# A change to a kernel

A Trainium2 kernel in raw Bass. Each change is traced through the code before it is run; then its result is given, and at the end why.

## The inputs

From the reference program:

~~~python
D_MODEL = 1024
BATCH = 1
SEQ = 256
DEPTH = 2
HGRN_HEADS = 4
HGRN_HEAD_DIM = 128
HGRN_WIDTH = HGRN_HEADS * HGRN_HEAD_DIM
HGRN_CHUNK = 64
SB_HEADS = 8
SB_HEAD_DIM = 64
SB_WIDTH = SB_HEADS * SB_HEAD_DIM
SB_BLOCK = 128
FFN_DIM = 3584
N_EXPERTS = 8
TOP_K = 2
RMS_EPS = 1e-6
IN_WIDTH = 4 * HGRN_WIDTH + 3 * SB_WIDTH + 2 * D_MODEL
GRID_W = 64
CTX_LEN = 256
HEAD_DIM = 64
MIX_WIDTH = D_MODEL
GROUP_WIDTH = MIX_WIDTH // 2
N_Q_HEADS = GROUP_WIDTH // HEAD_DIM
N_KV_HEADS = N_Q_HEADS // 4
KV_WIDTH = N_KV_HEADS * HEAD_DIM
HYENA_WIDTH = GROUP_WIDTH
HYENA_ORDER = 2
HYENA_SHORT_CONV = 3
HYENA_EMB = 33
HYENA_HIDDEN = 64
HYENA_DECAY_TARGET = 1e-2
HYENA_SHORT_DECAY_PCT = 0.3
HYENA_LONG_DECAY_PCT = 1.5
Q_BLOCK = 128
WINDOW = 128
NA_ROWS = 8
NA_COLS = 16
ROPE_THETA = 10000.0
EPS = 1e-6
NEG_INF = -1e30
N_EVEN = (DEPTH + 1) // 2
N_ODD = DEPTH // 2
EVEN_SPLITS = (GROUP_WIDTH, KV_WIDTH, KV_WIDTH, (HYENA_ORDER + 1) * HYENA_WIDTH, GROUP_WIDTH, HYENA_WIDTH)
def setup_inputs(seed=0):
    out = dict(first_inputs(seed))
    for name, value in second_inputs(seed + 1).items():
        if name != "x":
            out[name + "_2"] = value
    return out
def setup_inputs(seed=0):
    import zlib
    import numpy as np
    out = dict(_drawn_inputs(seed))
    spreads = {}
    factors = {'hgrn_lb_logits': 2.962,
     'hgrn_out_norm': 2.982,
     'glob_q_norm_2': 8.0,
     'glob_k_norm_2': 8.0,
     'hy_conv_b_2': 2.693,
     'win_q_norm_2': 8.0,
     'win_k_norm_2': 8.0,
     'win_sink_2': 8.0,
     'nat_q_norm_2': 8.0,
     'nat_k_norm_2': 8.0,
     'nat_rpb_2': 38.292}
    for name, (base, spread) in spreads.items():
        noise = np.random.default_rng([zlib.crc32(name.encode()), seed]).standard_normal(out[name].shape)
        drawn = base * np.exp(spread * noise) if base else spread * noise
        out[name] = jnp.asarray(drawn.astype(out[name].dtype))
    for name, factor in factors.items():
        out[name] = (out[name] * factor).astype(out[name].dtype)
    return out
~~~

## The kernel

This version passes the check below. Parts that the changes do not touch are left out, as marked.

~~~python
from contextlib import ExitStack
import numpy as np
import concourse.bass as bass
from concourse import mybir
F32 = mybir.dt.float32
F32R = mybir.dt.float32r
BF16 = mybir.dt.bfloat16
I32 = mybir.dt.int32
ACT = mybir.ActivationFunctionType
ALU = mybir.AluOpType
AX = mybir.AxisListType
P = 128
D = 1024
KD = D // P
S = 256
F = 3584
E = 8
PW = 2048
RING = 6
# ... lines 20 to 44 left out
 K_LOW) = np.cumsum([0, 128, 128, 128, 128, 128, 128, 128, 128, 896, 128, 256, 256, 512, 256]).tolist()
# ... lines 46 to 48 left out
S_MIX, S_FFN, S_FIN, S_NG, S_ON, S_LB, S_QK, S_CW, S_CB, S_SINK, S_ADA, S_ROUT, S_COND, S_HYP = np.cumsum(
    [0, 16, 16, 8, 16, 2, 8, 6, 36, 12, 8, 48, 64, 16]).tolist()
S_N = S_HYP + 3
def constants():
# ... lines 53 to 77 left out
    low = (np.arange(8)[None, :] < np.arange(8)[:, None]) * 1.0
# ... lines 79 to 98 left out
def two_blocks(nc, panels, x_in, ctx_in, consts_in, small_in, dft_in, decay_in, pos_in, w1_in, w2_in, w3_in,
               skip_in, rpb_in, out):
    stack = ExitStack()
    with stack:
        def sb(name, words, parts=P, dt=F32):
            return stack.enter_context(nc.sbuf_tensor(name, [parts, words], dt))
        sems = {}
        def sem(name):
            if name not in sems:
                sems[name] = stack.enter_context(nc.semaphore(name))
            return sems[name]
        seen = {}
        def nth(eng, name, k=1):
            key = (eng.engine, name)
            seen[key] = seen.get(key, 0) + k
            return seen[key]
        ring = sb("ring", RING * PW)
# ... lines 116 to 126 left out
        arena = sb("arena", 9728)
# ... lines 128 to 136 left out
        rt = sb("rt", 400)
        zrow = sb("zrow", 640, dt=BF16)
        ps = stack.enter_context(nc.psum_tensor("ps", [P, 8, 512], F32))
# ... lines 140 to 171 left out
        def moe_high(p, a, b):
            s = p % RING
            return M_high[:, s * PW + a:s * PW + b]
# ... lines 175 to 180 left out
        h3 = hT[:, :].rearrange("p (k n) -> p k n", k=KD)
# ... lines 182 to 200 left out
        def K(at, n=P):
            return cst[:, at:at + n]
        def bank(b, n=1):
            return ps[:, b:b + n, :].rearrange("p b n -> p (b n)")
# ... lines 205 to 212 left out
        def attention_units(layer):
            us = []
            def gqa(c, half, qt, stream, kind):
                r = slice(half * 64, half * 64 + 64)
                first = 0 if stream == 0 else 2
                us.append(dict(
                    half=half, keys=512 if stream == 0 else 256, kind=kind,
# ... lines 220 to 226 left out
            def neighbour(h, qt):
                half, c = h % 2, h // 2
                r = slice(half * 64, half * 64 + 64)
                us.append(dict(
                    half=half, keys=512, kind="neighbour",
# ... lines 232 to 264 left out
        hN = yT[:, 0:2048]
        yS = yT[:, 2048:3072]
        G = arena[:, 6144:8448]
        SEL = arena[:, 4096:6144]
        SELW = arena[:, 6144:8192]
        crowded = stack.enter_context(nc.sbuf_tensor("crowded", [1, 1], I32))
        block = stack.enter_context(nc.Block())
        LANDED = [sem(f"panel_landed_{s}") for s in range(RING)]
# ... lines 273 to 277 left out
        def _(sp):
            def load(p, s):
                sp.dma_start(ring[:, s * PW:(s + 1) * PW], panels[bass.ds(p, 1), :, :].rearrange("a p n -> p (a n)")) \
                  .then_inc(LANDED[s], 16)
# ... lines 282 to 305 left out
        def _(pe):
            at = [0]
            def mm(o, w, m, start, stop, skip=False):
                return nc.tensor.matmul(o, w, m, start=start, stop=stop, skip_group_check=skip)
            def landed(p, rounds=0):
                pe.wait_ge(LANDED[p % RING], 16 * (p // RING + 1) + rounds * 16)
# ... lines 312 to 357 left out
            def project1(layer):
# ... lines 359 to 361 left out
                for i in range(IN1):
# ... lines 363 to 365 left out
                    high = proj_high(i)
                    W = lambda a, b: (high[:, a:b], wide_low(q, a, b))
# ... lines 368 to 404 left out
            def hgrn():
                q = arena[:, 0:1024]
                kk = arena[:, 1024:2048]
                X = [arena[:, 5120:6144], arena[:, 6144:7168]]
# ... lines 409 to 448 left out
            def stick(layer):
                def L(g):
# ... lines 451 to 474 left out
                def stick_out(g):
                    W = arena[:, g * 3072 + 1536:(g + 1) * 3072]
# ... lines 477 to 523 left out
            def every_expert(p0):
                hb = [arena[:, 1024:1536], arena[:, 1536:2048]]
                def up(p, f, r):
                    landed(p, r)
                    landed(p + 1, r)
                    for j in range(2):
                        for m in range(2):
                            for k in range(KD):
                                a = (k % 4) * 512 + j * 256 + m * P
                                last = mm(bank(2 * j + f % 2)[:, m * 256:m * 256 + S], slot(p + k // 4, a, a + P),
                                          h3[:, k, 0:S], k == 0, k == KD - 1)
                                if j == 1 and m == 1 and k % 4 == 3:
                                    last.then_inc(DONE, 1)
                def down(p, f, r, count):
                    landed(p, r)
                    pe.wait_ge(sem("hidden_ready"), count)
                    for k in range(2):
                        for m in range(KD):
                            last = mm(bank(4 + m // 2)[:, (m % 2) * S:(m % 2 + 1) * S],
                                      slot(p, k * D + m * P, k * D + (m + 1) * P),
                                      hb[f % 2][:, k * S:(k + 1) * S], False, True, True)
                    last.then_inc(DONE, 1)
                def steps(e):
                    er = e * (FFN // RING)
                    pe.wait_ge(sem("accumulators_free"), e + accs[0])
                    for b in range(4):
                        zero(4 + b)
                    with pe.Fori(0, FSTEP // 2 - 1) as i:
                        up(p0 + 2, 1, er + i)
                        down(p0 + 4, 0, er + i, e * FSTEP + i * 2 + 1)
                        up(p0 + 5, 0, er + i)
# ... lines 555 to 560 stand in the diff
                    up(p0 + 41, 0, e * (FFN // RING))
                    down(p0 + 43, 1, e * (FFN // RING), e * FSTEP + FSTEP)
                steps(E - 1)
# ... lines 564 to 566 left out
            def dense_layer(p0):
# ... lines 568 to 574 left out
                def down(p, f):
                    for k in range(2):
                        a = (f % 2) * 512 + k * S
                        for m in range(KD):
                            last = mm3(bank(4 + m // 2)[:, (m % 2) * S:(m % 2 + 1) * S],
                                       W(p, k * D + m * P, k * D + (m + 1) * P),
                                       (hid_high[:, a:a + S], hid_low[:, a:a + S]), False, True, True)
                    last.then_inc(DONE, 1)
                def conditioning(p, n):
                    o = bank(2)[0:4, (n % 2) * S:(n % 2 + 1) * S]
                    for k in range(KD):
                        high, low = W(p, k * S, (k + 1) * S)
                        mm(o, cond_parts[:, 4 * k:4 * k + 4], high, k == 0, False)
                        last = mm(o, cond_parts[:, 4 * k:4 * k + 4], low, False, k == KD - 1)
                    last.then_inc(DONE, 1)
                def conditioning_turn(j):
                    pe.wait_ge(sem("ada_rows_copied"), j + 1)
                    for c in range(4):
                        last = nc.tensor.transpose(bank(3)[:, (4 * j + c) * 4:(4 * j + c) * 4 + 4],
                                                   ada_rows(j)[:, c * P:(c + 1) * P], cst[0:4, K_ID:K_ID + 4])
# ... lines 595 to 604 left out
                for i, (kind, n) in enumerate(DENSE):
# ... lines 606 to 612 left out
                    elif kind == "up":
# ... lines 614 to 616 left out
                        if n == 0:
                            pe.wait_ge(sem("accumulators_free"), 1)
# ... lines 619 to 627 left out
                        conditioning(p, n)
                    else:
                        pe.wait_ge(sem("hidden_split"), n + 1)
# ... lines 631 to 670 stand in the diff
                    for j in js:
                        if 4 * ex + j > 1:
                            pe.wait_ge(sem("rows_added"), 4 * ex + j - 1)
                        for m in range(2):
                            c = 2 * j + m
                            last = mm(bank(6 + j % 2)[:, m * S:(m + 1) * S], yS[:, c * P:(c + 1) * P],
                                      G[:, (ex + 1) * S:(ex + 2) * S], True, True)
                        last.then_inc(sem("rows_spread"), 1)
# ... lines 679 to 691 stand in the diff
                    for k in range(first, first + 4):
                        a = (k % 4) * 512
                        x = (xe_high(ex)[:, k * P:(k + 1) * P], xe_low(ex)[:, k * P:(k + 1) * P])
                        w = moe_high(p0 + p, a, a + 512), wide_low(p0 + p, a, a + 512)
                        last = mm3(bank(s % 2), x, w, k == 0, k == KD - 1)
                    last.then_inc(DONE, 1)
                def turn(s, i):
                    pe.wait_ge(sem("moe_hidden"), i * 2 + (s + 1))
                    for k in range(2):
                        last = nc.tensor.transpose(bank(2 + s % 2)[:, k * P:(k + 1) * P],
                                                   hd[s % 2][:, k * P:(k + 1) * P], K(K_ID))
                    last.then_inc(sem("moe_turned"), 1)
                def down(s, i):
# ... lines 705 to 707 left out
                    for k in range(2):
                        a = (s % 2) * 512 + k * P
                        for n in range(2):
                            b = k * D + n * 512
                            last = mm3(bank(4 + n), (hid_high[:, a:a + P], hid_low[:, a:a + P]),
                                       (moe_high(p0 + p, b, b + 512), wide_low(p0 + p, b, b + 512)),
                                       False, True, True)
                    last.then_inc(DONE, 1)
                def step(ex, f, i=0):
                    s = ex * FSTEP + f
                    if f == 0:
# ... lines 719 to 724 stand in the diff
                    if f == 1 and ex:
                        pe.wait_ge(sem("rows_copied"), ex)
                        scatter(ex - 1, (0, 1))
                    if f == 2 and ex:
                        scatter(ex - 1, (2, 3))
                    up(ex, s, 4, i)
                    if f == 1:
                        zero(4)
# ... lines 733 to 739 stand in the diff
                    with pe.Fori(0, 5) as i:
                        step(ex, 3, i)
                        step(ex, 4, i)
# ... lines 743 to 749 left out
            pe.wait_ge(sem("accumulators_free"), 1)
# ... lines 751 to 767 left out
            def hyena_filters():
# ... lines 769 to 776 left out
                def energy(o):
# ... lines 778 to 780 left out
                    for j in range(4):
                        last = mm(bank(3), K(K_ONE), proj[:, 9216 + j * 512:9216 + (j + 1) * 512], j == 0, j == 3)
# ... lines 783 to 824 left out
            def project2(layer):
                chunks = qk_chunks(layer)
                squares, swaps = qk_turns(layer)
                def X(k, a, b):
# ... lines 829 to 1021 left out
        def _(act):
            chain = [0]
            def step(ins):
                chain[0] += 1
                ins.then_inc(sem("scalar_steps"), 1)
                act.wait_ge(sem("scalar_steps"), chain[0])
            def f(o, i, fn, **kw):
                return nc.scalar.activation(o, i, fn, **kw)
# ... lines 1030 to 1040 left out
            def square_both(j):
# ... lines 1042 to 1044 left out
                f(h3[:, c, S:512], c3[:, c, :], ACT.Square).then_inc(sem("pair_squared"), 1)
# ... lines 1046 to 1048 left out
            def wide_part(p):
                act.wait_ge(LANDED[p % RING], 16 * (p // RING + 1))
# ... lines 1051 to 1057 left out
            def proj_part(p0, i):
# ... lines 1059 to 1062 left out
                act.wait_ge(LANDED[q % RING], 16 * (q // RING + 1))
# ... lines 1064 to 1067 left out
            def project1(layer):
# ... lines 1069 to 1071 left out
                for k in range(KD):
                    act.wait_ge(sem("h_ready"), nth(act, "h_ready"))
                    f(h_parts[:, k, S:512], h3[:, k, 0:S], ACT.Copy).then_inc(sem("h_parts_high"), 1)
                proj_part(p0, 1)
                proj_part(p0, 2)
                for i in range(IN1):
# ... lines 1078 to 1100 left out
                    elif t == 8:
                        act.wait_ge(sem("level_scores_ready"), nth(act, "level_scores_ready", 9))
                        f(arena[:, 8192:8704], bank(4), ACT.Copy).then_inc(sem("cross_copied"), 1)
# ... lines 1104 to 1109 left out
                    elif t == 11:
                        act.wait_ge(sem("hgrn_done"), nth(act, "hgrn_done"))
                        f(y_parts[:, 0:4, S:512], y3[:, 0:4, 0:S], ACT.Copy).then_inc(sem("y_parts_high"), 1)
# ... lines 1113 to 1167 left out
            def stick():
                def y_high(g):
                    act.wait_ge(sem("stick_o_ready"), nth(act, "stick_o_ready"))
                    f(y_parts[:, 4 + 2 * g:6 + 2 * g, S:512], bank(4).rearrange("p (c n) -> p c n", c=2),
                      ACT.Copy).then_inc(sem("y_parts_high"), 1)
                def stick_log(g):
                    L = arena[:, g * 3072:g * 3072 + 1536]
                    act.wait_ge(sem("stick_z_ready"), nth(act, "stick_z_ready"))
                    step(f(L.rearrange("p (h t) -> p h t", h=4), ps[:, 0:4, 0:384], ACT.Abs))
                    step(f(L, L, ACT.Exp, scale=-1.0))
                    f(L, L, ACT.Ln, bias=ones1).then_inc(sem("stick_log_ready"), 1)
                def stick_exp(g):
                    W = arena[:, g * 3072 + 1536:(g + 1) * 3072]
# ... lines 1181 to 1183 left out
            def every_expert(p0):
                sg = [arena[:, 0:512], arena[:, 512:1024]]
                def silu(p, f_, more):
                    act.wait_ge(DONE, more + (p + 1))
# ... lines 1188 to 1193 left out
            def high_part(p, before, rounds):
                act.wait_ge(LANDED[p % RING], rounds * 16 + 16 * (p // RING + 1))
                act.wait_ge(DONE, before + (p - 2))
                f(split(W_high, p, 0, PW), ring[:, (p % RING) * PW:(p % RING + 1) * PW], ACT.Copy) \
                    .then_inc(sem("panel_high"), 1)
            def dense_layer(p0):
                for k in range(KD):
                    act.wait_ge(sem("h_ready"), nth(act, "h_ready"))
                    f(h_high[:, k * S:(k + 1) * S], h3[:, k, 0:S], ACT.Copy).then_inc(sem("h_high_ready"), 1)
                high_part(p0 + 1, 0, 0)
                def multiplied_panel(i):
# ... lines 1205 to 1209 left out
                    elif kind == "cond" and n % 2:
# ... lines 1211 to 1213 left out
                        f(ada_rows(n // 2), bank(2)[0:4, :], ACT.Copy).then_inc(sem("ada_rows_copied"), 1)
                    if i and DENSE[i - 1][0] == "up":
# ... lines 1216 to 1218 left out
                        f(hid_high[:, a:a + 512], arena[:, 1024 + a:1536 + a], ACT.Copy) \
                            .then_inc(sem("hidden_high"), 1)
                for i in range(2, len(DENSE)):
                    if i >= 3:
                        multiplied_panel(i - 3)
# ... lines 1224 to 1236 stand in the diff
                    f(hid_high[:, a:a + S], bank(2 + s % 2)[:, 0:S], ACT.Copy).then_inc(sem("moe_hidden_high"), 1)
                def tokens_high(ex):
                    act.wait_ge(sem("tokens_gathered"), ex + 1)
                    f(xe_high(ex), bank(6, 2), ACT.Copy).then_inc(sem("tokens_high"), 1)
                def rows(ex):
                    act.wait_ge(DONE, p0 + first_of(ex * FSTEP + FSTEP) + (3 if ex < E - 1 else 1))
                    f(yS, bank(4, 2), ACT.Copy).then_inc(sem("rows_copied"), 1)
                def step(ex, fs, i=0):
                    s = ex * FSTEP + fs
                    p = first_of(s + 1)
                    if fs == 1 and ex:
                        rows(ex - 1)
                    high(p, i)
                    if fs == FSTEP - 1 and ex < E - 1:
                        tokens_high(ex + 1)
                    if s:
                        hidden_high(s - 1, i)
                    if s < STEPS - 1:
                        high(p + 1, i)
                    act.wait_ge(DONE, i * 6 + (p0 + first_of(s) + 2))
# ... lines 1257 to 1265 stand in the diff
                    with act.Fori(0, 5) as i:
                        step(ex, 3, i)
# ... lines 1268 to 1273 left out
            f(cond_k[:, :, 0, :], cond[:, :].rearrange("p (k s) -> p k s", s=2), ACT.Copy).then_inc(sem("cond_high"), 1)
            for layer in range(2):
# ... lines 1276 to 1290 left out
                norm_root(S, MEAN_BANK[1])
                if layer == 0:
# ... lines 1293 to 1298 stand in the diff
                                bias=rt[:, 34 + tb:35 + tb])
                        if tb == 0:
                            step(ins)
# ... lines 1302 to 1309 stand in the diff
                        every_expert(panel[0])
                    with act.Else():
# ... lines 1312 to 1321 left out
            def modulated_high(layer):
                for k, s in ([(k, s) for k in range(KD) for s in range(2)] if layer == 0 else
                             [(k, s) for s in range(2) for k in range(KD)]):
                    act.wait_ge(sem("h_scaled"), nth(act, "h_scaled"))
                    f(y_parts[:, k, s * S:(s + 1) * S], h3[:, k, s * S:(s + 1) * S], ACT.Identity,
# ... lines 1327 to 1365 left out
            def narrow_part(p0, p):
                q = p0 + p
                act.wait_ge(LANDED[q % RING], 16 * (q // RING + 1))
# ... lines 1369 to 1372 left out
            def project2(layer):
# ... lines 1374 to 1385 left out
                for p in range(IN2):
# ... lines 1387 to 1396 left out
                    f(o, i, ACT.Silu if p >= 9 else ACT.Copy).then_inc(sem("pair_copied"), 1)
# ... lines 1398 to 1406 left out
            def hyena():
                nat = yT[:, :]
                for j in range(8):
                    act.wait_ge(sem("natural_ready"), nth(act, "natural_ready"))
                    f(nat[:, j * 512:(j + 1) * 512], bank(j % 2), ACT.Copy).then_inc(sem("natural_copied"), 1)
            def out_split_high():
                def panel_high(j):
                    q = panel[0] + j
                    act.wait_ge(LANDED[q % RING], 16 * (q // RING + 1))
# ... lines 1416 to 1420 left out
                act.wait_ge(LANDED[q % RING], 16 * (q // RING + 1))
# ... lines 1422 to 1435 left out
            def attend(layer):
                us = attention_units(layer)
                n = len(us)
                def turned_copy(j):
# ... lines 1440 to 1443 left out
                    f(probsT(j)[:, 0:kk], bank(2 + j % 2)[:, 0:kk], ACT.Copy).then_inc(sem("probsT_ready"), 1)
                for i in range(n + 2):
                    if i < n:
# ... lines 1447 to 1450 left out
                        if u["kind"] != "plain":
# ... lines 1452 to 1454 left out
                            f(scores_sb(i)[:, S:512], bank(6 + i % 2)[:, 0:S], ACT.Copy, scale=0.125) \
# ... lines 1456 to 1491 left out
        def _(pool):
            pool.memset(zrow[:, :], 0.0).then_inc(sem("accumulators_free"), 1)
            for layer in range(2):
                k = arena[:, 1024:2048]
                for lv in range(8):
# ... lines 1497 to 1501 left out
                    E = arena[:, 3072 + (lv % 2) * 1024:][:, 0:1024]
                    X = arena[:, 5120 + (lv % 2) * 1024:][:, 0:1024]
# ... lines 1504 to 1509 stand in the diff
                    pool.wait_ge(sem("taps_squared"), 1)
                    pool.wait_ge(sem("taps_combined"), 1)
# ... lines 1512 to 1514 left out
                pool.tensor_tensor(hp, a[:, :, 0, :], a[:, :, 1, :], ALU.add)
                pool.tensor_tensor(hm, a[:, :, 0, :], a[:, :, 1, :], ALU.subtract).then_inc(sem("taps_combined"), 1)
        @block.vector
        def _(dve):
            chain = [0]
            def step(ins):
                chain[0] += 1
                ins.then_inc(sem("vector_steps"), 1)
                dve.wait_ge(sem("vector_steps"), chain[0])
# ... lines 1524 to 1528 left out
            def signal(ins, name):
                ins.then_inc(sem(name), 1)
                made[name] = made.get(name, 0) + 1
                dve.wait_ge(sem(name), made[name])
            made = {}
            def announce(name):
                dve.sem_inc(sem(name), 1)
                made[name] = made.get(name, 0) + 1
# ... lines 1537 to 1539 left out
            def norm(col, low=None):
                root()
                for k in range(KD):
                    V.scalar_tensor_tensor(h3[:, k, 0:S], x3[:, k, :], sml[:, col + k:col + k + 1], rstd[:, 0:S],
                                           ALU.mult, ALU.mult).then_inc(sem("h_ready"), 1)
                    if low and k:
                        low(k - 1)
                if low:
                    low(KD - 1)
            def project1_low(k):
                dve.wait_ge(sem("h_parts_high"), nth(dve, "h_parts_high"))
                V.tensor_tensor(h_parts[:, k, 0:S], h3[:, k, 0:S], h_parts[:, k, S:512].bitcast(F32),
                                ALU.subtract).then_inc(sem("h_parts_ready"), 1)
            def dense_low(k):
                dve.wait_ge(sem("h_high_ready"), nth(dve, "h_high_ready"))
                V.tensor_tensor(h_low[:, k * S:(k + 1) * S], h3[:, k, 0:S], h_high[:, k * S:(k + 1) * S].bitcast(F32),
                                ALU.subtract).then_inc(sem("h_split"), 1)
            def wide_part(p):
                dve.wait_ge(sem("wide_panel_high"), nth(dve, "wide_panel_high"))
                V.tensor_tensor(wide_low(p, 0, PW), ring[:, (p % RING) * PW:(p % RING + 1) * PW],
                                wide_high(p, 0, PW).bitcast(F32), ALU.subtract).then_inc(sem("wide_panel_split"), 1)
# ... lines 1561 to 1620 left out
            def hgrn(layer):
# ... lines 1622 to 1662 left out
                def level(lv):
# ... lines 1664 to 1673 left out
                    X = arena[:, 5120 + (lv % 2) * 1024:][:, 0:1024]
# ... lines 1675 to 1681 left out
                def hgrn_normed():
# ... lines 1683 to 1685 left out
                    for j in range(2):
# ... lines 1687 to 1691 left out
                        ins = V.tensor_tensor(y3[:, 2 * j:2 * j + 2, 0:S], t.rearrange("p (a n) -> p a n", a=2),
# ... lines 1693 to 1699 left out
            def stick():
# ... lines 1701 to 1713 left out
                def stick_softplus(g):
                    L = arena[:, g * 3072:g * 3072 + 1536]
# ... lines 1716 to 1720 left out
                def stick_weights(g):
                    W = arena[:, g * 3072 + 1536:(g + 1) * 3072]
# ... lines 1723 to 1752 left out
            def low_part(p, count):
                dve.wait_ge(sem("panel_high"), count)
                V.tensor_tensor(split(W_low, p, 0, PW), ring[:, (p % RING) * PW:(p % RING + 1) * PW],
                                split(W_high, p, 0, PW).bitcast(F32), ALU.subtract).then_inc(sem("panel_split"), 1)
# ... lines 1757 to 1783 left out
            def conditioned():
                dve.wait_ge(sem("ada_turned"), ADA)
                for layer in range(2):
                    v = bank(3)[:, 96 * layer:96 * layer + 96].rearrange("p (c a s) -> p a c s", a=2, s=2)
                    o = ada(layer, 0, 48).rearrange("p (c s) -> p c s", s=2)
                    step(V.tensor_tensor(o, v[:, 0, :, :], sml[:, S_ADA + 24 * layer:S_ADA + 24 * layer + 24]
                                         .unsqueeze(2).to_broadcast([P, 24, 2]), ALU.add))
                    step(V.tensor_tensor(o, o, v[:, 1, :, :], ALU.add))
            dve.wait_ge(sem("inputs_landed"), 48)
            for layer in range(2):
# ... lines 1794 to 1800 left out
                if layer == 0:
                    dense_layer(panel[0])
                    panel[0] += len(DENSE)
                    for j in range(4):
                        o = xT[:, j * 512:(j + 1) * 512]
                        signal(V.tensor_tensor(o, o, bank(4 + j), ALU.add), "x_part")
                    made["accumulators_free"] = 1
                    announce("accumulators_free")
# ... lines 1809 to 1867 stand in the diff
                def low(p, i=0):
                    q = p0 + p
                    dve.wait_ge(sem("moe_panel_high"), i * 6 + (p + 1))
                    V.tensor_tensor(wide_low(q, 0, PW), ring[:, (q % RING) * PW:(q % RING + 1) * PW],
                                    moe_high(q, 0, PW).bitcast(F32), ALU.subtract).then_inc(sem("moe_split"), 1)
# ... lines 1873 to 1881 left out
                def add_rows(ex, js):
                    for j in js:
                        dve.wait_ge(sem("rows_spread"), 4 * ex + j + 1)
                        o = xT[:, j * 512:(j + 1) * 512]
                        V.tensor_tensor(o, o, bank(6 + j % 2), ALU.add).then_inc(sem("rows_added"), 1)
                def step(ex, f, i=0):
                    s = ex * FSTEP + f
                    p = first_of(s + 1)
                    low(p, i)
                    if f == FSTEP - 1 and ex < E - 1:
                        tokens_low(ex + 1)
                    if s:
                        hidden_low(s - 1, i)
                    if f == 1 and ex:
                        add_rows(ex - 1, (0, 1))
                    if f == 2 and ex:
                        add_rows(ex - 1, (2, 3))
                    if s < STEPS - 1:
                        low(p + 1, i)
                    dve.wait_ge(sem("moe_gate"), i * 2 + (s + 1))
                    V.tensor_tensor(hb[s % 2], sg[s % 2], bank(s % 2)[:, 256:512], ALU.mult) \
                        .then_inc(sem("moe_hidden"), 1)
                    if s < STEPS - 1:
                        low(p + 2, i)
                low(0)
                tokens_low(0)
                low(1)
# ... lines 1909 to 1918 left out
            def every_expert(p0):
                sg = [arena[:, 0:512], arena[:, 512:1024]]
                hb = [arena[:, 1024:1536], arena[:, 1536:2048]]
                def gated(p, f, more, count):
                    dve.wait_ge(DONE, more + (p + 2))
# ... lines 1924 to 1930 left out
                def weigh(e):
                    w = arena[:, bass.ds(e * S + 2048, S)].unsqueeze(1).to_broadcast([P, 2, S])
# ... lines 1933 to 1936 left out
                            .then_inc(sem("expert_weighed"), 1)
                    dve.wait_ge(sem("expert_weighed"), e * 4 + 4)
# ... lines 1939 to 1944 stand in the diff
                    gated(p0 + 41, 0, e * FFN, e * FSTEP + (FSTEP + 1))
                    dve.wait_ge(DONE, e * FFN + (p0 + 44))
# ... lines 1947 to 1956 left out
            for j in range(4):
                announce("x_part")
            def hyena_filters():
                def hidden(n):
# ... lines 1961 to 1965 left out
                    step(V.tensor_scalar(arg, bank(3)[0:64, 0:S], sml[0:64, S_HYP + n:S_HYP + n + 1],
                                         sml[0:64, S_HYP + 2:S_HYP + 3], ALU.add, ALU.mult))
                    step(V.tensor_scalar(turn, arg, 1.0 / (2 * PI), None, ALU.mult))
                    step(V.tensor_scalar(turn, turn, 12582912.0, None, ALU.add))
                    step(V.tensor_scalar(turn, turn, 12582912.0, None, ALU.subtract))
                    for part in (6.28125, 0.0019350051879882812, 3.019916050561733e-07):
                        step(V.scalar_tensor_tensor(arg, turn, -part, arg, ALU.mult, ALU.add))
                    signal(V.tensor_scalar(arg, arg, 3.1415925, -3.1415925, ALU.min, ALU.max), "filter_phase_ready")
                def taps(o):
                    dve.wait_ge(sem("filter_taps_sum"), nth(dve, "filter_taps_sum"))
                    dve.wait_ge(sem("filter_tables_landed"), 16 * 4)
                    for tb in range(2):
                        d = proj[:, 8192 + tb * 512:8192 + (tb + 1) * 512].unsqueeze(1).to_broadcast([P, 2, 512])
                        step(V.tensor_tensor(TAPS[o][:, tb * 1024:(tb + 1) * 1024].rearrange("p (d n) -> p d n", d=2),
                                             ps[:, 4 + 2 * tb:6 + 2 * tb, :], d, ALU.mult))
                    signal(V.memset(TAPS[o][0:1, 512:1024], 0.0), "taps_ready")
# ... lines 1982 to 1984 left out
                def spectrum(o):
# ... lines 1986 to 1988 left out
                    for m in range(2):
                        for cs in range(2):
                            t = arena[:, ((o * 2 + m) * 2 + cs) * 512:][:, 0:512]
                            step(V.tensor_tensor(t, bank(4 + 2 * m + cs), proj[:, 3456:3968], ALU.mult))
                            if cs == 0:
                                step(V.tensor_tensor(t, t, arena[:, 8704 + o * 512:8704 + (o + 1) * 512], ALU.add))
# ... lines 1995 to 2000 left out
                for k in range(KD):
                    ins = V.scalar_tensor_tensor(x3[:, k, :], x3[:, k, :], sml[:, S_FIN + k:S_FIN + k + 1],
# ... lines 2003 to 2225 left out
def kernel(**inputs):
# ... lines 2227 to 2243 left out
        last = None
# ... lines 2245 to 2294 left out
    both = np.stack([a["c_2"][0], a["c_ctx_2"]])
# ... lines 2296 to 2311 left out
~~~

## The check

Each version is built for the chip and then run in the instruction-level simulator with its race detector on. The run must end, and the outputs must be finite and agree with the reference within bounds. A version can fail by a data race, a semaphore race, a deadlock, NaN or inf, wrong values, a read of memory that it has not written, or a refusal by the build. The simulator fills memory that was never written with NaN and refuses most reads of bytes that still belong to an earlier tile. The race detector takes semaphore waits and drains, with what follows from them, as order. Queue order serves between TensorE's matmuls and transposes, except in the row-tile case below; on another engine it does not order a compute instruction's write after an earlier compute instruction's read, whatever the distance. It also counts as data races, when nothing orders them, two engines on one PSUM bank and 32-partition quadrant, reads included; two matmuls from different row tiles of one tiling mode into one bank and quadrant; and two Pool instructions in which different Q7 cores both read or both write the same 16 partitions, the cores being counted from each operand's start partition. A wait on an engine's compute instruction covers its earlier compute instructions. Most reads of SBUF or PSUM bytes last written under another tensor's name are refused, padding included.

## Change 1, to the kernel above

~~~diff
--- before.py
+++ after.py
@@ -555,6 +555,7 @@
                         down(p0 + 7, 1, er + i, e * FSTEP + i * 2 + 2)
                     up(p0 + 38, 1, er)
                     down(p0 + 40, 0, er, e * FSTEP + (FSTEP - 1))
+                combine()
                 up(p0, 0, 0)
                 with pe.Fori(0, E - 1) as e:
                     steps(e)
@@ -631,40 +632,48 @@
                         down(p, n)
             def router():
                 nth(pe, "h_ready", 3 * KD)
-                for tb in range(2):
-                    for k in range(KD):
-                        if tb == 0:
-                            pe.wait_ge(sem("h_ready"), nth(pe, "h_ready"))
-                        last = mm(bank(1)[:, tb * 8:tb * 8 + 8], h3[:, k, tb * P:(tb + 1) * P],
+                for k in range(KD):
+                    pe.wait_ge(sem("h_ready"), nth(pe, "h_ready"))
+                    for tb in range(2):
+                        last = mm(bank(tb)[:, 0:8], h3[:, k, tb * P:(tb + 1) * P],
                                   sml[:, S_ROUT + k * 8:S_ROUT + k * 8 + 8], k == 0, k == KD - 1)
                 last.then_inc(sem("logits_ready"), 1)
-                for j in range(4):
+                for j in (2, 3, 0, 1):
                     tb, half = j // 2, j % 2
-                    if j == 1:
+                    if j == 0:
                         pe.wait_ge(sem("logits_copied"), nth(pe, "logits_copied"))
                     for c in range(4):
                         last = nc.tensor.transpose(bank(j)[:, c * P:(c + 1) * P],
                                                    h3[:, half * 4 + c, tb * P:(tb + 1) * P], K(K_ID))
                 last.then_inc(sem("h_turned"), 1)
                 pe.wait_ge(sem("selected_ready"), nth(pe, "selected_ready"))
-                s0, s1 = rt[:, 40:48], rt[:, 48:56]
+                both = rt[:, 40:56]
                 o = bank(7)
-                mm(o[:, 0:8], K(K_STRICT), s0, True, True)
-                mm(o[:, 8:16], K(K_ONE), s0, True, False)
-                mm(o[:, 8:16], K(K_STRICT), s1, False, True)
-                mm(o[:, 16:24], K(K_ONE), s0, True, False)
-                mm(o[:, 16:24], K(K_ONE), s1, False, True).then_inc(sem("places_ready"), 1)
+                mm(o[:, 0:16], K(K_STRICT), both, True, False, True)
+                mm(o[:, 8:24], K(K_ONE), both, False, False, True)
+                mm(o[:, 16:24], K(K_ONE), rt[:, 40:48], False, True, True).then_inc(sem("places_ready"), 1)
+                pe.wait_ge(sem("h_tokens_copied"), nth(pe, "h_tokens_copied"))
+                pe.wait_ge(sem("selection_ready"), nth(pe, "selection_ready"))
+                gather_tokens(0)
+                pe.wait_ge(sem("weighted_selection_ready"), nth(pe, "weighted_selection_ready"))
+                for j in range(16):
+                    last = nc.tensor.transpose(bank(2 + j // 4)[:, (j % 4) * P:(j % 4 + 1) * P],
+                                               SELW[:, j * P:(j + 1) * P], K(K_ID))
+                last.then_inc(sem("slot_weights_ready"), 1)
+                pe.wait_ge(sem("crowded_ready"), nth(pe, "crowded_ready"))
+            def gather_tokens(ex):
+                for half in range(2):
+                    for c in range(4):
+                        for tb in range(2):
+                            last = mm(bank(6 + half)[:, c * P:(c + 1) * P],
+                                      hN[:, tb * D + (half * 4 + c) * P:][:, 0:P],
+                                      SEL[:, ex * S + tb * P:ex * S + (tb + 1) * P], tb == 0, tb == 1)
+                last.then_inc(sem("tokens_gathered"), 1)
+            def combine():
                 pe.wait_ge(sem("combine_diagonals_ready"), nth(pe, "combine_diagonals_ready"))
                 for b in range(4):
                     last = mm(bank(4 + b), K(K_ONE), arena[:, 4096 + b * 512:4096 + (b + 1) * 512], True, True)
                 last.then_inc(sem("combine_ready"), 1)
-                pe.wait_ge(sem("weighted_selection_ready"), nth(pe, "weighted_selection_ready"))
-                for j in range(16):
-                    last = nc.tensor.transpose(bank(4, 4)[:, j * P:(j + 1) * P], SELW[:, j * P:(j + 1) * P], K(K_ID))
-                last.then_inc(sem("slot_weights_ready"), 1)
-                pe.wait_ge(sem("slot_weights_copied"), nth(pe, "slot_weights_copied"))
-                pe.wait_ge(sem("h_tokens_copied"), nth(pe, "h_tokens_copied"))
-                pe.wait_ge(sem("crowded_ready"), nth(pe, "crowded_ready"))
             def compact_experts(p0):
                 hd = [arena[:, 1024:1280], arena[:, 1536:1792]]
                 def scatter(ex, js):
@@ -679,13 +688,7 @@
                 def gather(ex):
                     if ex > 1:
                         pe.wait_ge(sem("rows_added"), 4 * (ex - 1))
-                    for half in range(2):
-                        for c in range(4):
-                            for tb in range(2):
-                                last = mm(bank(6 + half)[:, c * P:(c + 1) * P],
-                                          hN[:, tb * D + (half * 4 + c) * P:][:, 0:P],
-                                          SEL[:, ex * S + tb * P:ex * S + (tb + 1) * P], tb == 0, tb == 1)
-                    last.then_inc(sem("tokens_gathered"), 1)
+                    gather_tokens(ex)
                 def up(ex, s, first, i):
                     p = first_of(s) + first // 4
                     pe.wait_ge(sem("moe_split"), i * 6 + (p + 1))
@@ -719,6 +722,8 @@
                         pe.wait_ge(sem("tokens_split"), ex + 1)
                     if f == FSTEP - 1 and ex < E - 1:
                         gather(ex + 1)
+                    if ex == 0 and f == 1:
+                        pe.wait_ge(sem("slot_weights_copied"), 1)
                     up(ex, s, 0, i)
                     if s:
                         turn(s - 1, i)
@@ -733,7 +738,6 @@
                         zero(5)
                     if s:
                         down(s - 1, i)
-                gather(0)
                 for ex in range(E):
                     for f in range(3):
                         step(ex, f)
@@ -1224,13 +1228,14 @@
                     high_part(p0 + i, 0, 0)
                 for i in range(len(DENSE) - 3, len(DENSE)):
                     multiplied_panel(i)
+            def moe_panel_high(q, i=0):
+                act.wait_ge(LANDED[q % RING], i * 16 + 16 * (q // RING + 1))
+                f(moe_high(q, 0, PW), ring[:, (q % RING) * PW:(q % RING + 1) * PW], ACT.Copy) \
+                    .then_inc(sem("moe_panel_high"), 1)
             def compact_experts(p0):
                 sg = [arena[:, 0:256], arena[:, 512:768]]
                 def high(p, i=0):
-                    q = p0 + p
-                    act.wait_ge(LANDED[q % RING], i * 16 + 16 * (q // RING + 1))
-                    f(moe_high(q, 0, PW), ring[:, (q % RING) * PW:(q % RING + 1) * PW], ACT.Copy) \
-                        .then_inc(sem("moe_panel_high"), 1)
+                    moe_panel_high(p0 + p, i)
                 def hidden_high(s, i):
                     act.wait_ge(sem("moe_turned"), i * 2 + (s + 1))
                     a = (s % 2) * 512
@@ -1257,9 +1262,9 @@
                     f(sg[s % 2], bank(s % 2)[:, 0:S], ACT.Silu).then_inc(sem("moe_gate"), 1)
                     if s < STEPS - 1:
                         high(p + 2, i)
-                high(0)
                 tokens_high(0)
-                high(1)
+                act.wait_ge(sem("slot_weights_ready"), nth(act, "slot_weights_ready"))
+                f(G[:, S:S + 2048], bank(2, 4), ACT.Copy).then_inc(sem("slot_weights_copied"), 1)
                 for ex in range(E):
                     for fs in range(3):
                         step(ex, fs)
@@ -1293,6 +1298,8 @@
                     dense_layer(panel[0])
                     panel[0] += len(DENSE)
                 else:
+                    moe_panel_high(panel[0])
+                    moe_panel_high(panel[0] + 1)
                     act.wait_ge(sem("router_max_ready"), nth(act, "router_max_ready"))
                     for tb in range(2):
                         ins = f(rt[:, 16 + 8 * tb:24 + 8 * tb], rt[:, 8 * tb:8 * tb + 8], ACT.Exp,
@@ -1302,8 +1309,6 @@
                     ins.then_inc(sem("router_exp_ready"), 1)
                     act.wait_ge(sem("h_turned"), nth(act, "h_turned"))
                     f(hN, bank(0, 4), ACT.Copy).then_inc(sem("h_tokens_copied"), 1)
-                    act.wait_ge(sem("slot_weights_ready"), nth(act, "slot_weights_ready"))
-                    f(G[:, S:], bank(4, 4), ACT.Copy).then_inc(sem("slot_weights_copied"), 1)
                     act.wait_ge(sem("crowded_ready"), nth(act, "crowded_ready"))
                     many = act.value_load(crowded[0:1, 0:1], min_val=0, max_val=1)
                     with act.If(many == 1):
@@ -1504,6 +1509,13 @@
                     v = lambda a: a.rearrange("p (n two b) -> p n two b", two=2, b=1 << lv)[:, :, 0, :]
                     pool.tensor_tensor(v(X), v(k), v(E), ALU.mult).then_inc(sem("level_k_ready"), 1)
                 seen[(pool.engine, "level_scores_ready")] += 2
+            pool.wait_ge(sem("selection_ready"), nth(pool, "selection_ready"))
+            for tb in range(2):
+                ins = pool.tensor_tensor(SELW.rearrange("p (e t n) -> p e t n", e=8, t=2)[:, :, tb, :],
+                                         SEL.rearrange("p (e t n) -> p e t n", e=8, t=2)[:, :, tb, :],
+                                         rt[:, 200 + 8 * tb:208 + 8 * tb].unsqueeze(2).to_broadcast([P, 8, P]),
+                                         ALU.mult)
+            ins.then_inc(sem("weighted_selection_ready"), 1)
             for o in range(2):
                 pool.wait_ge(sem("taps_ready"), nth(pool, "taps_ready"))
                 if o:
@@ -1809,59 +1821,55 @@
                     conditioned()
             L = rt[:, 0:16]
             dve.wait_ge(sem("logits_ready"), nth(dve, "logits_ready"))
-            signal(V.tensor_copy(L, bank(1)[:, 0:16]), "logits_copied")
             L3 = L.rearrange("p (t e) -> p t e", t=2)
+            signal(V.tensor_copy(L3, ps[:, 0:2, 0:8]), "logits_copied")
             step(V.tensor_reduce(rt[:, 32:34], L3, AX.X, ALU.max))
             signal(V.tensor_scalar(rt[:, 34:36], rt[:, 32:34], -1.0, None, ALU.mult), "router_max_ready")
-            for tb in range(2):
-                l = rt[:, 8 * tb:8 * tb + 8]
-                other = l.unsqueeze(1).to_broadcast([P, 8, 8])
-                own = l.unsqueeze(2).to_broadcast([P, 8, 8])
-                more = rt[:, 64:128].rearrange("p (a b) -> p a b", a=8)
-                tie = rt[:, 128:192].rearrange("p (a b) -> p a b", a=8)
-                low = K(K_LOW, 64).rearrange("p (a b) -> p a b", a=8)
-                step(V.tensor_tensor(more, other, own, ALU.is_gt))
-                step(V.tensor_tensor(tie, other, own, ALU.is_equal))
-                step(V.tensor_tensor(tie, tie, low, ALU.mult))
-                step(V.tensor_tensor(more, more, tie, ALU.add))
-                step(V.tensor_reduce(rt[:, 40 + 8 * tb:48 + 8 * tb], more, AX.X, ALU.add))
-            signal(V.tensor_scalar(rt[:, 40:56], rt[:, 40:56], 1.5, None, ALU.is_lt), "selected_ready")
+            other = L3.unsqueeze(2).to_broadcast([P, 2, 8, 8])
+            own = L3.unsqueeze(3).to_broadcast([P, 2, 8, 8])
+            more = rt[:, 64:192].rearrange("p (t a b) -> p t a b", t=2, a=8)
+            tie = rt[:, 256:384].rearrange("p (t a b) -> p t a b", t=2, a=8)
+            low = K(K_LOW, 64).rearrange("p (a b) -> p a b", a=8).unsqueeze(1).to_broadcast([P, 2, 8, 8])
+            step(V.tensor_tensor(more, other, own, ALU.is_gt))
+            step(V.tensor_tensor(tie, other, own, ALU.is_equal))
+            step(V.tensor_tensor(tie, tie, low, ALU.mult))
+            step(V.tensor_tensor(more, more, tie, ALU.add))
+            step(V.tensor_reduce(rt[:, 40:56], rt[:, 64:192].rearrange("p (a b) -> p a b", a=16), AX.X, ALU.add))
+            sel = rt[:, 40:56]
+            signal(V.tensor_scalar(sel, sel, 1.5, None, ALU.is_lt), "selected_ready")
             dve.wait_ge(sem("router_exp_ready"), nth(dve, "router_exp_ready"))
-            step(V.tensor_tensor(rt[:, 16:32], rt[:, 16:32], rt[:, 40:56], ALU.mult))
+            step(V.tensor_tensor(rt[:, 16:32], rt[:, 16:32], sel, ALU.mult))
             step(V.tensor_reduce(rt[:, 36:38], rt[:, 16:32].rearrange("p (t e) -> p t e", t=2), AX.X, ALU.add))
             step(V.reciprocal(rt[:, 38:40], rt[:, 36:38]))
             step(V.tensor_tensor(rt[:, 200:216].rearrange("p (t e) -> p t e", t=2),
                                  rt[:, 16:32].rearrange("p (t e) -> p t e", t=2),
                                  rt[:, 38:40].unsqueeze(2).to_broadcast([P, 2, 8]), ALU.mult))
             dve.wait_ge(sem("places_ready"), nth(dve, "places_ready"))
-            step(V.tensor_copy(rt[:, 216:240], bank(7)[:, 0:24]))
-            dg = arena[:, 4096:6144].rearrange("p (e t n) -> p e t n", e=8, t=2)
-            for tb in range(2):
-                ins = V.tensor_tensor(dg[:, :, tb, :], K(K_ID).unsqueeze(1).to_broadcast([P, 8, P]),
-                                      rt[:, 200 + 8 * tb:208 + 8 * tb].unsqueeze(2).to_broadcast([P, 8, P]), ALU.mult)
-                if tb == 0:
-                    step(ins)
-            signal(ins, "combine_diagonals_ready")
-            comb = arena[:, 2048:4096]
-            dve.wait_ge(sem("combine_ready"), nth(dve, "combine_ready"))
-            step(V.tensor_copy(comb, bank(4, 4)))
-            place, sel, total = rt[:, 216:232], rt[:, 40:56], rt[:, 232:240]
-            step(V.tensor_scalar(place, place, 1.0, None, ALU.add))
-            step(V.tensor_tensor(place, place, sel, ALU.mult))
-            step(V.tensor_scalar(place, place, -1.0, None, ALU.add))
-            step(V.tensor_reduce(rt[:, 240:241], total, AX.X, ALU.max))
+            place = rt[:, 216:232]
+            step(V.tensor_reduce(rt[:, 240:241], bank(7)[:, 16:24], AX.X, ALU.max))
             signal(V.tensor_scalar(crowded[0:1, 0:1], rt[0:1, 240:241], float(SLOTS), None, ALU.is_gt),
                    "crowded_ready")
+            step(V.scalar_tensor_tensor(place, bank(7)[:, 0:16], 1.0, sel, ALU.add, ALU.mult))
+            step(V.tensor_scalar(place, place, -1.0, None, ALU.add))
             sel4 = SEL.rearrange("p (e t n) -> p e t n", e=8, t=2)
-            selw4 = SELW.rearrange("p (e t n) -> p e t n", e=8, t=2)
             for tb in range(2):
                 step(V.tensor_tensor(sel4[:, :, tb, :], K(K_IOTA).unsqueeze(1).to_broadcast([P, 8, P]),
                                      place[:, 8 * tb:8 * tb + 8].unsqueeze(2).to_broadcast([P, 8, P]), ALU.is_equal))
-                step(V.tensor_tensor(selw4[:, :, tb, :], sel4[:, :, tb, :],
-                                     rt[:, 200 + 8 * tb:208 + 8 * tb].unsqueeze(2).to_broadcast([P, 8, P]), ALU.mult))
-            announce("weighted_selection_ready")
-            dve.wait_ge(sem("slot_weights_ready"), nth(dve, "slot_weights_ready"))
-            announce("accumulators_free")
+            announce("selection_ready")
+            def combine():
+                dve.wait_ge(sem("tokens_gathered"), 1)
+                dve.wait_ge(sem("slot_weights_ready"), 1)
+                dg = arena[:, 4096:6144].rearrange("p (e t n) -> p e t n", e=8, t=2)
+                for tb in range(2):
+                    ins = V.tensor_tensor(dg[:, :, tb, :], K(K_ID).unsqueeze(1).to_broadcast([P, 8, P]),
+                                          rt[:, 200 + 8 * tb:208 + 8 * tb].unsqueeze(2).to_broadcast([P, 8, P]),
+                                          ALU.mult)
+                    if tb == 0:
+                        step(ins)
+                signal(ins, "combine_diagonals_ready")
+                dve.wait_ge(sem("combine_ready"), nth(dve, "combine_ready"))
+                step(V.tensor_copy(arena[:, 2048:4096], bank(4, 4)))
+                announce("accumulators_free")
             def compact_experts(p0):
                 sg = [arena[:, 0:256], arena[:, 512:768]]
                 hb = [arena[:, 1024:1280], arena[:, 1536:1792]]
@@ -1939,6 +1947,7 @@
                     announce("accumulators_free")
                     V.tensor_tensor(xT[:, :], xT[:, :], arena[:, 6144:8192], ALU.add).then_inc(sem("expert_added"), 1)
                     dve.wait_ge(sem("expert_added"), e + 1)
+                combine()
                 gated(p0, 0, 0, 1)
                 with dve.Fori(0, E - 1) as e:
                     steps(e)
~~~

### Trace

1. The hunks, in order.
   - PE `every_expert`: calls `combine()` first.
   - PE `router`: logits go to banks 0 and 1; the h transposes run in bank order 2, 3, 0, 1; the places use three matmuls in bank 7; `gather_tokens(0)` goes to banks 6 and 7; the SELW transposes go to banks 2..5; `combine` is split off.
   - PE `compact_experts`: `gather` reuses `gather_tokens`, a `slot_weights_copied` wait is added at ex 0, f 1, and `gather(0)` goes.
   - ACT: `moe_panel_high` is hoisted, its first two calls come before the router exps, and the G copy moves into the compact branch.
   - Pool: writes SELW from SEL and `rt[:, 200:216]`.
   - DVE: merged ranking with `tie` in `rt[:, 256:384]`, places read straight from bank 7, earlier `crowded_ready`, new `selection_ready`, and a `combine` for the dense-expert branch.

2. Logits. Each k waits once for `h_ready`, 8 waits in all as before. Groups for tb 0 and 1 are open together, but in banks 0 and 1, so neither start flag clears the other's bits. `ps[:, 0:2, 0:8]` is [P,2,8] and matches `L3`. Does a transpose overwrite unread logits? j=2 and j=3 use banks 2 and 3; j=0 comes after `logits_copied`, which covers both banks. While DVE reads banks 0 and 1, PE writes only 2 and 3. Earlier readers of these banks stand before the `h_ready` chain (ACT root, then DVE norm). Closed.

3. hN: bank j = 2*tb+half is still at hN offset tb*1024+half*512, as `bank(0, 4)` is copied in bank order.

4. Places. The first matmul (start) writes columns 0:16 with STRICT·s0 and STRICT·s1. The PSUM page of the Trainium skill states that a starting matmul clears the written bits of its whole 2 KiB bank. The second, without start, covers 8:24: columns 8:16 have set bits and add ONE·s0; columns 16:24 have clear bits and are overwritten with ONE·s1. The third adds ONE·s0 to 16:24. Results: STRICT·s0, STRICT·s1+ONE·s0, ONE·(s0+s1), the same three as before. All three pass skip=True, so the group check is skipped for the changed group shape.

5. Ranking. `other` has free steps (8,0,1), `own` (8,1,0), `low` (0,8,1): three free dims, which fits the three 3-D patterns of a tensor_tensor. `more[t,a,b] = l[b] > l[a]`, with `low` true for b<a. The reduction of `(a b)` with a=16 gives 16 sums into 40:56. `tie` ends at 384 of 400 and misses 200:241. Does anything live in 241:400 across this point? The lines that place `ada` and the other long-lived values are left out; no printed use lies there.

6. `scalar_tensor_tensor(place, bank7, 1.0, sel, add, mult)` gives (place+1)*sel, then -1 follows: the old three steps. One PSUM tensor input only, legal on VectorE. `crowded` is the maximum of 16:24, the old `total`. `crowded_ready` now comes before the place read of bank 7. Can PE overwrite bank 7 early? Its next write there is `gather_tokens(0)`, behind `selection_ready`, which is announced after all the waited steps. Closed.

7. Pool. It waits `selection_ready`, reads SEL and rt 200:216 (both finished by waited DVE steps) and writes 6144:8192 of the arena. Operands are SBUF, 128 partitions from 0, [128,8,128]: each core keeps its own partitions. The block stands after the layer loop, so its nth is 1. Only the second instruction increments, and that wait covers the first. Pool's earlier X writes in 5120:7168 were consumed by PE before DVE reached the router. PE reads SELW after `weighted_selection_ready`.

8. The SELW transposes write banks 2..5. Banks 2 and 3 were read by ACT's hN copy; PE waited `h_tokens_copied` before the gather. ACT reads banks 6 and 7 in `tokens_high(0)` while PE may still write 2..5: different banks. ACT then waits `slot_weights_ready` and copies to G 256:2304, arena 6400:8448, which overlaps SELW only after PE has read it.

9. Compact, first trips. PE step(0,0) writes bank 0 only, with no turn. Step(0,1) waits `slot_weights_copied` >= 1, then up in bank 1, turn(0) in bank 2, `zero(4)`, `zero(5)`. Everything touching 2..5 follows the wait. Could this hang? ACT does the G copy before its first step, needing only `slot_weights_ready`, which PE raises in the router. No cycle. Scatter reads G from ex=1. Middle trip: gather(2) at ex=1 still waits `rows_added` >= 4. Last: gather(7) raises `tokens_gathered` to 8, the router having given the first.

10. Panel counts. The two early calls give `moe_panel_high` 1 and 2 in the order p=0, p=1; DVE `low(0)` and `low(1)` expect 1 and 2. In the other branch nobody needs them. Could SP overwrite slot p0 while ACT reads? PE waits `h_tokens_copied`, a later ACT instruction, before the DONE that frees the slot. Closed.

11. Could the early LANDED wait hang? ACT now needs panels p0 and p0+1 before the exps, and DVE needs `router_exp_ready` only after `selected_ready`. If SP issued those loads only after reading `crowded`, a cycle would form. The SP lines are left out. The ring of six slots needs only DONE from before the router to load them; no printed line puts them behind `crowded_ready`.

12. Does the early write of `M_high` hit live bytes? It is 6*2048 words; its placement is left out. PE still reads h3 and sml, DVE uses rt. The output projection is over, as the norm follows it. No printed overlap exists. Likewise `xe_high` is written while PE may read SELW, but G stays live throughout compact, and only arena 6144:6400 of SELW lies outside the G part in use; the placement of xe is not printed.

13. `every_expert`. DVE `combine` waits `tokens_gathered` (SEL read by PE) and `slot_weights_ready` (which follows Pool's read of SEL), then writes dg over SEL. PE writes banks 4..7 after the diagonals; nobody else is reading those banks. DVE copies to 2048:4096, then announces `accumulators_free`. PE's up uses banks 0 and 2 meanwhile, and `steps(0)` waits e + `accs[0]`, the same count as before.

14. In compact, `accumulators_free` is now one lower. Does a later wait need it? The only printed PE waits are the start (1), layer 0 (1), and `steps` in the other branch. Since that branch adds to the count in a way compact does not, a later common wait on it would be awkward. A wait just before the branch, in the left-out lines, cannot be checked.

15. Weighing: no fault follows from the printed lines. The riskiest new access is PE's turn(0) and zeroing of banks 2..5 against ACT's G copy, closed by `pe.wait_ge(sem("slot_weights_copied"), 1)`. The remaining doubt is in unseen placement of `M_high` and rt 256:384 and in SP's load order. The forecast is a pass.

Verdict before the run: it passes the check (chance of passing: 77 in 100).

### Result

The version deadlocked.

~~~text
DeadlockException: Deadlock detected!
simulate(): machine quiescent with 61 timeline(s) still parked — deadlock:
  core 0 I-13825: parked on SemWait { wait: SyncWait { sync_type: semaphore, id: 236, ant_name: Some("filter_phase_ready"), wait_mode: sem_ge_imm, wait_value: Some(1), wait_reg: None }, receive_overhead_ns: 8 }
  core 0 I-14643: parked on SemWait { wait: SyncWait { sync_type: semaphore, id: 170, ant_name: Some("taps_ready"), wait_mode: sem_ge_imm, wait_value: Some(1), wait_reg: None }, receive_overhead_ns: 35 }
[cut]
~~~

## Trying a fix

The message shows two parked waits: `filter_phase_ready` and `taps_ready`, both for at least 1; the rest is cut. VectorE signals both inside `hyena_filters`, after `step` calls, so VectorE is likely parked on `vector_steps`. VectorE's `step` adds to `chain[0]` when code is traced and then waits for that total. Change 1 moves two of these steps into `combine()`, called only in `every_expert`. When the compact branch runs, `chain[0]` has counted both but `vector_steps` never receives them, so the first `step` after the branches waits for two more than can arrive. The old code made both steps before the branches. A repair can keep `chain` out of `combine()`. The first product needs no wait, since the signal on the second covers it. The bank copy still needs one, which `combine_diagonals_ready`, counted only there, can supply without a new semaphore.

~~~diff
--- before.py
+++ after.py
@@ -1865,9 +1865,7 @@
                                           rt[:, 200 + 8 * tb:208 + 8 * tb].unsqueeze(2).to_broadcast([P, 8, P]),
                                           ALU.mult)
-                    if tb == 0:
-                        step(ins)
                 signal(ins, "combine_diagonals_ready")
                 dve.wait_ge(sem("combine_ready"), nth(dve, "combine_ready"))
-                step(V.tensor_copy(arena[:, 2048:4096], bank(4, 4)))
+                signal(V.tensor_copy(arena[:, 2048:4096], bank(4, 4)), "combine_diagonals_ready")
                 announce("accumulators_free")
             def compact_experts(p0):
~~~

With no `step` left in `combine()`, `chain[0]` and `vector_steps` agree after either branch. Inside the branch the signals wait for 1 and 2. TensorE waits for 1, and the second increment follows `combine_ready`, which follows that wait, so it cannot race. `accumulators_free` is still announced after the finished copy. What remains is a fault hidden behind the deadlock: a left-out wait that counts `accumulators_free`, or an overlap in unprinted placements. A pass is likely. Chance of passing: 84 in 100.

The patched version passed the check.

The pass confirms that keeping `step` out of `combine()` removes the deadlock. It does not show that the new waits in `combine()` ran: the run likely took the compact branch, and it was not made on a chip. The patch cures the fault. It gives up no part of the change; it drops a wait between two independent products, and the wait for the copy stays. No run tested either of its two edits alone. VectorE's wait on `vector_steps` is not among the printed message lines; it follows from the code and from the pass.

## Why change 1 failed

A helper that counts while the program is written may be used inside a runtime branch only if no code written later outside that branch relies on its count, or if count and semaphore are made to agree on every path. The rule comes from the code of `step`. Before the change the same steps stood ahead of the branch and always ran, so both counts agreed. A chip would hang as well, since nothing else printed raises `vector_steps`; not run.

The trace in hindsight. Step 13 followed `combine` only in the branch where it runs and did not ask what its Python counters do when that branch is skipped. VectorE's own branch lines are left out, but ScalarE's `with act.If(many == 1):` and the trace's own account show the form of the branch. The other deciding lines are printed: `chain[0] += 1`, `dve.wait_ge(sem("vector_steps"), chain[0])`, `step(ins)` and `step(V.tensor_copy(arena[:, 2048:4096], bank(4, 4)))`. The older code of `every_expert` gives a hint: it waits with counts written out, as in `dve.wait_ge(sem("expert_added"), e + 1)`.

Step 14 put the right kind of question, a count that differs between the branches, but only for `accumulators_free`, and passed over `vector_steps`. Step 11 looked for a hang in the panel loads. Step 15 named PSUM banks, unseen placement and SP's load order as risks, and its clause that no fault follows from the printed lines is false, since those lines are enough to show this one. The later `step(V.tensor_scalar(arg, bank(3)[0:64, 0:S], ...` is printed and would have shown a wait 2 too high.

To carry over. When code moves from straight-line flow into a runtime branch, list every build-time counter its helpers advance (`chain`, `made`, `nth`). For each one used after the branch, compare its value with what the semaphore holds on each path, taken or not.
